# A change to a kernel

A Trainium2 kernel in raw Bass. Each change is traced through the code before it is run; then its result is given, and at the end why.

## The inputs

From the reference program:

~~~python
D_MODEL = 1024
BATCH = 1
SEQ = 512
DEPTH = 2
N_EVEN = (DEPTH + 1) // 2
N_ODD = DEPTH // 2
EPS = 1e-6
N_MOD = 6
ATTN_WIDTH = D_MODEL // 2
HEAD_DIM = 64
N_HEADS = ATTN_WIDTH // HEAD_DIM
Q_PER_KV = 4
N_KV_HEADS = N_HEADS // Q_PER_KV
KV_WIDTH = N_KV_HEADS * HEAD_DIM
WINDOW = 128
BLOCK = 128
CONV_WIDTH = D_MODEL - ATTN_WIDTH
CONV_K = 3
IN_WIDTH = ATTN_WIDTH + 2 * KV_WIDTH + 3 * CONV_WIDTH
SPLITS = (ATTN_WIDTH,
          ATTN_WIDTH + KV_WIDTH,
          ATTN_WIDTH + 2 * KV_WIDTH,
          ATTN_WIDTH + 2 * KV_WIDTH + CONV_WIDTH,
          ATTN_WIDTH + 2 * KV_WIDTH + 2 * CONV_WIDTH)
MIX_OUT_WIDTH = ATTN_WIDTH + CONV_WIDTH
POOL_SIZES = (2, 4, 8, 16)
N_POOL_GROUPS = len(POOL_SIZES)
POOL_GROUP = D_MODEL // N_POOL_GROUPS
N_EXPERTS = 16
N_EXPERT_GROUPS = 4
EXPERTS_PER_GROUP = N_EXPERTS // N_EXPERT_GROUPS
TOP_K = 2
EXPERT_FF = 256
kernel_name = "hybrid_swa_conv_pool_grouped_moe_adaln"
_drawn_inputs = setup_inputs
def setup_inputs(seed: int = 0) -> dict:
    key = jax.random.key(seed)
    ks = jax.random.split(key, 20)
    f32 = jnp.float32
    nrm = lambda k, shape, sc: jax.random.normal(k, shape, f32) * sc
    return {
        "x": nrm(ks[0], (BATCH, SEQ, D_MODEL), 1.0),
        "c": nrm(ks[1], (BATCH, D_MODEL), 1.0),
        "w_ada": nrm(ks[2], (DEPTH, D_MODEL, N_MOD * D_MODEL), 0.5 * D_MODEL ** -0.5),
        "b_ada": nrm(ks[3], (DEPTH, N_MOD * D_MODEL), 0.02),
        "norm_mix": 1.0 + nrm(ks[4], (DEPTH, D_MODEL), 0.05),
        "norm_ffn": 1.0 + nrm(ks[5], (DEPTH, D_MODEL), 0.05),
        "w_in": nrm(ks[6], (N_EVEN, D_MODEL, IN_WIDTH), D_MODEL ** -0.5),
        "w_out": nrm(ks[7], (N_EVEN, MIX_OUT_WIDTH, D_MODEL), MIX_OUT_WIDTH ** -0.5),
        "sinks": nrm(ks[8], (N_EVEN, N_HEADS), 0.5),
        "conv_w": nrm(ks[9], (N_EVEN, CONV_K, CONV_WIDTH), CONV_K ** -0.5),
        "w_pool": nrm(ks[10], (N_ODD, N_POOL_GROUPS, POOL_GROUP, POOL_GROUP), POOL_GROUP ** -0.5),
        "pool_scale": 1.0 + nrm(ks[11], (N_ODD, D_MODEL), 0.1),
        "w_router": nrm(ks[12], (D_MODEL, N_EXPERTS), D_MODEL ** -0.5),
        "b_router": nrm(ks[13], (N_EXPERTS,), 0.01),
        "w_gate": nrm(ks[14], (DEPTH, N_EXPERTS, D_MODEL, EXPERT_FF), D_MODEL ** -0.5),
        "w_up": nrm(ks[15], (DEPTH, N_EXPERTS, D_MODEL, EXPERT_FF), D_MODEL ** -0.5),
        "w_down": nrm(ks[16], (DEPTH, N_EXPERTS, EXPERT_FF, D_MODEL), EXPERT_FF ** -0.5),
        "norm_final": 1.0 + nrm(ks[17], (D_MODEL,), 0.05),
    }
def setup_inputs(seed=0):
    import zlib
    import numpy as np
    out = dict(_drawn_inputs(seed))
    spreads = {}
    factors = {'sinks': 3.131}
    for name, (base, spread) in spreads.items():
        noise = np.random.default_rng([zlib.crc32(name.encode()), seed]).standard_normal(out[name].shape)
        drawn = base * np.exp(spread * noise) if base else spread * noise
        out[name] = __import__('jax').numpy.asarray(drawn.astype(out[name].dtype))
    for name, factor in factors.items():
        out[name] = (out[name] * factor).astype(out[name].dtype)
    return out
~~~

## The kernel

This version passes the check below. Parts that the changes do not touch are left out, as marked.

~~~python
from contextlib import ExitStack
import concourse.bass as bass
from concourse import mybir
F32 = mybir.dt.float32
BF16 = mybir.dt.bfloat16
I32 = mybir.dt.int32
U32 = mybir.dt.uint32
ALU = mybir.AluOpType
ACT = mybir.ActivationFunctionType
AX = mybir.AxisListType
P = 128
SEQ, D = 512, 1024
T = SEQ // P
KD = D // P
LAYERS = 2
# ... lines 16 to 21 left out
HD, HEADS, KVH = 64, 8, 2
GH = HEADS // KVH
AW = HEADS * HD
K0, V0, B0, C0, X0 = AW, AW + 128, AW + 256, AW + 256 + 512, AW + 256 + 1024
CC = 4
E, EG, EPG, FF = 16, 4, 4, 256
NSLOT = 4
# ... lines 29 to 37 stand in the diff
    0, 128, 256, 512, 640, 768, 776, 792, 796, 797)
POOL_MAX = 16
M_IN, M_FIRST, M_WIDE, M_END = 0, P + POOL_MAX, P + POOL_MAX, 2 * (P + POOL_MAX)
def trunk(nc, x, c, w_ada, b_ada, norm_mix, norm_ffn, w_in, w_out, sinks, conv_w, w_pool, pool_scale,
          w_router, b_router, w_gate, w_up, w_down, norm_final, consts, pool_mats, out, mod_dram, xhat_dram, h_dram):
    ctx = ExitStack()
    with ctx:
        ctx.enter_context(nc.allow_non_contiguous_dma(reason="vectors of 1024 channels, 128k + p at partition p"))
        def sb(name, shape, dt=F32):
            return ctx.enter_context(nc.sbuf_tensor(name, shape, dt))
        def sem(name):
            return ctx.enter_context(nc.semaphore(name))
# ... lines 50 to 76 left out
        cst = sb("cst", [P, C_END])
        ident, before = cst[:, C_ID:C_ID + P], cst[:, C_BEF:C_BEF + P]
        ones = cst[:, C_ONE:C_ONE + P]
        WORK = 42 * 256
        work = sb("work", [P, WORK])
        at = [0]
        def take(n):
            at[0] += n
            assert at[0] <= WORK, at[0]
            return work[:, at[0] - n:at[0]]
# ... lines 87 to 94 left out
        at[0] = 0
# ... lines 96 to 103 left out
        at[0] -= 2 * D
# ... lines 105 to 107 left out
        tok_i = take(E).bitcast(U32)
        gslot = take(E)
        posm = take(T * E).rearrange("p (t e) -> p t e", t=T)
        rtab = take(T * E * TC // 2).bitcast(BF16).rearrange("p (t e c) -> p t e c", t=T, e=E)
        tab = take(2 * EPG * TC)
        ovtab = take(8)
        ovtok = take(1).bitcast(U32)
        ovgate = take(1)
        ovr = take(T * TC // 2).bitcast(BF16).rearrange("p (t c) -> p t c", t=T)
# ... lines 117 to 122 stand in the diff
        gmix = [gbc[:, :], acc[:, 0, :]]
        nfin = gmix[1]
        junk = work[:, 10 * D:10 * D + D // 2].bitcast(BF16)
        mixt = xu[:, 2 * D:4 * D].rearrange("p (b d) -> p b d", b=2)
        sel_tile = sb("sel_tile", [P, T * E], BF16)[:, :]
        cstb = sb("cstb", [P, 2 * P], BF16)
        sig_tile = sb("sig_tile", [P, T * E])[:, :]
# ... lines 130 to 143 left out
        flag = sb("flag", [P, LAYERS], I32)
        maxn = sb("maxn", [P, LAYERS])
        psA = ctx.enter_context(nc.psum_tensor("psA", [P, 1024], F32))
        ps2 = ctx.enter_context(nc.psum_tensor("ps2", [P, 512], F32))
        ps3 = ctx.enter_context(nc.psum_tensor("ps3", [P, 512], F32))
        ps4 = ctx.enter_context(nc.psum_tensor("ps4", [P, 512], F32))
        ps5 = ctx.enter_context(nc.psum_tensor("ps5", [P, 512], F32))
        psY = ctx.enter_context(nc.psum_tensor("psY", [P, 1024], F32))
        mix_ps = [psY, psY, psA, psY]
        pool_ps = [[ps2[:, :], ps3[:, :], ps4[:, :], ps5[:, :]],
                   [psA[:, 0:512], psA[:, 512:1024], psY[:, 0:512], psY[:, 512:1024]]]
        gu_ps = [ps3, ps4]
        tile_ps = [ps3, ps4]
        first_ps = [psY[:, 0:512], psY[:, 512:1024], psA[:, 0:512], psA[:, 512:1024], ps2[:, :], ps3[:, :]]
        const_in = sem("const_in")
        x_in = [sem(f"x_in{t}") for t in range(T)]
        c_in, small_in = sem("c_in"), sem("small_in")
        eps_ready, brow_clear = sem("eps_ready"), sem("brow_clear")
        ada_in = [sem(f"ada_in{b}") for b in range(ABUF)]
        bias_in = sem("bias_in")
        vrow_in, vcol_banked, condb_ready = sem("vrow_in"), sem("vcol_banked"), sem("condb_ready")
        first_in = [sem(f"first_in{q}{half}") for q in range(PAIRS - 1) for half in "ab"]
# ... lines 166 to 187 left out
        link_dve = sem("link_dve")
# ... lines 189 to 191 left out
        proj_act, proj_dve = sem("proj_act"), sem("proj_dve")
        scores_ready, scores_read = sem("scores_ready"), sem("scores_read")
        negmax_ready, exp_done = sem("negmax_ready"), sem("exp_done")
        rden_ready, prob_ready = sem("rden_ready"), sem("prob_ready")
        probT_banked, probT_ready = sem("probT_banked"), sem("probT_ready")
        att_banked, att_ready = sem("att_banked"), sem("att_ready")
        mix_banked = sem("mix_banked")
# ... lines 199 to 205 stand in the diff
        xg_in = [sem(f"xg_in{j}") for j in range(4)]
        xT_banked, xT_act, xT_dve = sem("xT_banked"), sem("xT_act"), sem("xT_dve")
        gu_done, sil_ready, hid_ready = sem("gu_done"), sem("sil_ready"), sem("hid_ready")
        hT_banked, hT_ready = sem("hT_banked"), sem("hT_ready")
        dn_done, y_ready = sem("dn_done"), sem("y_ready")
        y_out = [sem(f"y_out{j}") for j in range(2)]
        h_stored = sem("h_stored")
# ... lines 213 to 236 left out
        act_before = [sum(n in ACT_SIDE for n, _ in PROJ[:m]) for m in range(len(PROJ) + 1)]
        BESIDE = [([7], [8]), ([9], [10]), ([11], [12]), ([13], [14]), ([15], [16]), ([17], [])] + [([], [])] * 3
        LAG = 2
        PLACES = [5, 15] + [3, 3, 2] * 6 + [3, 2, 2, 2, 2, 1] + [0] * 3
        assert sum(PLACES) == NPC * KD
        def place_macs(i):
            at = sum(PLACES[:i])
            return range(at, at + PLACES[i])
        def place_totals(i):
            def summed(i):
                if i < 2:
                    return max(i, 0)
                return NPC if i == len(PLACES) - 1 else max(1, sum(PLACES[:i - LAG + 1]) // KD)
# ... lines 250 to 252 left out
        LOADS = {0: ("c", C0), KD: ("x", X0), KD + 4: ("b", B0)}
# ... lines 254 to 257 left out
        def loop_experts(eng, body, first=0):
            for e in range(4 * first):
                body(e, e % 4, e // 4)
            with eng.Fori(first, E // 4 - 1) as i:
                for j in range(4):
                    body(4 * i + j, j, i)
            for j in range(4):
                body(E - 4 + j, j, E // 4 - 1)
# ... lines 266 to 268 left out
        def overflow_sync(sp, l):
            sp.wait_ge(dn_done, HEAD + E * (l + 1))
            sp.wait_ge(flag_ready, l + 1)
            most = sp.value_load(flag[0:1, l:l + 1], min_val=0, max_val=SEQ)
# ... lines 273 to 289 left out
        def _(sp):
# ... lines 291 to 335 left out
            for n in range(NPC * KD):
                if n in LOADS:
                    name, at0 = LOADS[n]
                    dst = {"c": win_c, "x": win_x, "b": win_b}[name]
                    sp.dma_start(dst, wsrc[:, :, at0:at0 + 512]).then_inc(win_in[name], 16)
# ... lines 341 to 385 left out
        def _(pool):
# ... lines 387 to 409 left out
            for l in range(LAYERS):
# ... lines 411 to 426 left out
                def scatter(e):
# ... lines 428 to 430 left out
                    elif e:
                        pool.wait_ge(y_out[(e - 1) % 2], 16 * (l * E // 2 + (e - 1) // 2 + 1))
                    else:
                        pool.wait_ge(h_stored, 16 * T * (l + 1))
                    pool.indirect_dma_start(
                        out=h_dram[l], out_offset=bass.IndirectOffsetOnAxis(tok_i[:, e:e + 1], 0),
# ... lines 437 to 444 stand in the diff
                        out=xg[:, e % 4, :], out_offset=None, in_=xhat_dram[l],
                        in_offset=bass.IndirectOffsetOnAxis(tok_i[:, e:e + 1], 0),
                        bounds_check=SEQ - 1, oob_is_err=False).then_inc(xg_in[e % 4], 16)
                    if e >= 3:
                        scatter(e - 3)
                for e in range(E - 3, E):
# ... lines 451 to 453 left out
                pool.wait_ge(flag_ready, l + 1)
                most = pool.value_load(flag[0:1, l:l + 1], min_val=0, max_val=SEQ)
                bound, zero = pool.alloc_register(f"bound{l}"), pool.to_reg(0)
                with pool.If(most > P):
                    with pool.Fori(0, ROUNDS * E) as n:
# ... lines 459 to 466 left out
                        pool.indirect_dma_start(
                            out=h_dram[l], out_offset=bass.IndirectOffsetOnAxis(ovtok[:, 0:1], 0),
                            in_=yrow[:, 0, :], in_offset=None, bounds_check=bound, oob_is_err=False,
                            compute_op=ALU.add).then_inc(ov_out[l], 16)
        @block.scalar
        def _(act):
            alink = [0]
            def link(ins):
                alink[0] += 1
                ins.then_inc(link_act, 1)
                act.wait_ge(link_act, alink[0])
            act.sem_inc(hT_ready, HEAD)
            act.dma_start(craw[:, :], c[0].rearrange("(p k) -> p k", k=KD)).then_inc(c_in, 16)
            act.dma_start(cst[:, :], consts).then_inc(const_in, 16)
# ... lines 481 to 487 left out
            def ada_out(n):
# ... lines 489 to 492 left out
                act.activation(mrow[0:2 * 32, b, :], ps5[0:2 * 32, :], ACT.Copy).then_inc(row_copied, 1)
# ... lines 494 to 516 left out
            def first_rows(q):
# ... lines 518 to 520 left out
                act.activation(mrow[:, q % 2, :], ps5[:, :], ACT.Copy).then_inc(first_row, 1)
# ... lines 522 to 578 left out
            def empty_probT(u):
# ... lines 580 to 583 left out
                if b:
                    act.activation(probT[:, 0, :], ps2[:, :], ACT.Copy)
                act.activation(probT[:, 1, :], ps3[:, :], ACT.Copy).then_inc(probT_ready, 1)
            def empty_att(b):
                act.wait_ge(att_banked, KVH * (b + 1))
                act.activation(attnT[:, :, b * P:(b + 1) * P], ps4[:, :].rearrange("p (c s) -> p c s", c=4),
# ... lines 590 to 613 left out
            def expert_loop(l):
                def xT_half(e, j, i):
                    act.wait_ge(xT_banked, l * E + e + 1)
                    for k in range(KD // 2):
                        ins = act.activation(xgT[:, j % 2, k, :], turned_ps(e)[:, k * P:(k + 1) * P], ACT.Identity,
                                             scale=scl[:, 2 * l + 1, k:k + 1], bias=modc[:, 2 * l + 1, 0, k:k + 1])
                    ins.then_inc(xT_act, 1)
                def silu(e, j, i):
                    act.wait_ge(gu_done, l * E + e + 1)
                    act.activation(sil[:, j % 2, :], gu_ps[j % 2][:, 0:FF], ACT.Silu).then_inc(sil_ready, 1)
                def body(e, j, i):
                    static = isinstance(e, int)
                    if not static or e + 1 < E:
                        act.wait_ge(hid_ready, HEAD + l * E + e)
                        silu(e + 1, j + 1, i)
                    act.wait_ge(hT_banked, HEAD + l * E + e + 1)
                    act.wait_ge(dn_done, HEAD + l * E + e)
                    act.activation(hT.rearrange("p a s -> p (a s)"), ps2[:, 0:2 * P], ACT.Copy).then_inc(hT_ready, 1)
# ... lines 632 to 638 stand in the diff
                loop_experts(act, body)
                act.wait_ge(flag_ready, l + 1)
                most = act.value_load(flag[0:1, l:l + 1], min_val=0, max_val=SEQ)
                with act.If(most > P):
                    with act.Fori(0, ROUNDS * E) as n:
                        act.wait_ge(ov_xb[l], n + 1)
                        for k in range(KD):
                            ins = act.activation(xgT[:, 0, k, :], psA[:, k * P:(k + 1) * P], ACT.Identity,
                                                 scale=scl[:, 2 * l + 1, k:k + 1],
                                                 bias=modc[:, 2 * l + 1, 0, k:k + 1])
                        ins.then_inc(ov_xT[l], 1)
                        act.wait_ge(ov_gu[l], n + 1)
                        act.activation(sil[:, 0, :], ps3[:, 0:FF], ACT.Silu).then_inc(ov_sil[l], 1)
                        act.wait_ge(ov_hb[l], n + 1)
                        act.activation(hT.rearrange("p a s -> p (a s)"), ps2[:, 0:2 * P], ACT.Copy
                                       ).then_inc(ov_hT[l], 1)
            for l in range(LAYERS):
# ... lines 656 to 678 left out
                act.activation(sig_tile, ps2[:, 0:T * E], ACT.Sigmoid).then_inc(sig_ready, 1)
                expert_loop(l)
# ... lines 681 to 684 left out
        def _(dve):
            dlink = [0]
            def link(ins):
                dlink[0] += 1
                ins.then_inc(link_dve, 1)
                dve.wait_ge(link_dve, dlink[0])
            def ada_mul(n):
# ... lines 692 to 700 left out
                dve.scalar_tensor_tensor(total, adaw[:, n % ABUF, :], cond[:, k:k + 1], total if k else brow[:, :],
                                         ALU.mult, ALU.add).then_inc(mac_step, 1)
            def norm(s, t):
                dve.wait_ge(std_done, s * T + t + 1)
                link(dve.reciprocal(rstd[:, t:t + 1], rstd[:, t:t + 1]))
                dve.tensor_scalar(xhat[:, t, :], h[:, t, :], rstd[:, t:t + 1], None, ALU.mult
                                  ).then_inc(xhat_ready, 1)
            def scales(s):
                dve.wait_ge(modc_in[s], 16 if s == 2 else 32)
                dve.scalar_tensor_tensor(scl[:, s, :], modc[:, s, 1, :], 1.0, normc[:, s, :], ALU.add, ALU.mult
# ... lines 711 to 717 left out
            def first_bias():
                dve.wait_ge(vcol_banked, 1)
                dve.tensor_copy(modc[:, 0, :, :], ps4[:, 32:32 + 2 * KD].rearrange("p (a k) -> p a k", a=2))
                dve.tensor_copy(cvw[:, :, :], ps4[:, 32 + V_CONV:32 + V_ROWS].rearrange("p (j c) -> p j c", j=3))
                link(dve.tensor_copy(normc[:, 0:3:2, :],
                                     ps4[:, 32 + V_MIX:32 + V_CONV].rearrange("p (l k) -> p l k", l=2)))
            def first_pair(q):
                ks = slice(2 * q, 2 * q + 2)
                dve.wait_ge(first_col, q + 1)
                link(dve.tensor_tensor(modc[:, 0, :, ks], modc[:, 0, :, ks],
                                       ps4[:, 4 * q:4 * q + 4].rearrange("p (a k) -> p a k", a=2), ALU.add))
                dve.scalar_tensor_tensor(scl[:, 0, ks], modc[:, 0, 1, ks], 1.0, normc[:, 0, ks], ALU.add, ALU.mult
# ... lines 730 to 734 left out
                for k in range(2 * q, 2 * q + 2):
                    dve.tensor_scalar(uT[:, k, :], uT[:, k, :], scl[:, 0, k:k + 1], modc[:, 0, 0, k:k + 1],
                                      ALU.mult, ALU.add).then_inc(uT_ready, 1)
            def spread(s, t):
                dve.wait_ge(tile_banked, 2 * (s // 2 * T + t) + 2)
                for q in range(KD // 2):
                    k = KD // 2 + q
                    ins = dve.tensor_scalar(uT[:, k, t * P:(t + 1) * P], tile_ps[1][:, q * P:(q + 1) * P],
                                            scl[:, s, k:k + 1], modc[:, s, 0, k:k + 1], ALU.mult, ALU.add)
                ins.then_inc(uT_dve, 1)
            def mix_in(t):
                dve.wait_ge(mix_banked, t + 1)
                link(dve.tensor_tensor(mixt[:, t % 2, :], mix_ps[t][:, :], gmix[0], ALU.mult))
                dve.tensor_tensor(h[:, t, :], h[:, t, :], mixt[:, t % 2, :], ALU.add
                                  ).then_inc(h_ready, 1)
            def spread_pool(half):
                for q in (1, 3):
                    k = half * KD // 2 + q
                    dve.wait_ge(pool_banked, k + 1)
                    dve.tensor_scalar(pooled[:, k, :], pool_ps[half][q], scl[:, 2, k:k + 1], None, ALU.mult
                                      ).then_inc(pooled_dve, 1)
            def pool_in(half, t):
                dve.wait_ge(mix_banked, T + half * T + t + 1)
                part = h[:, t, half * 512:(half + 1) * 512]
                ins = dve.tensor_tensor(part, part, pool_ps[half][t], ALU.add)
# ... lines 760 to 766 left out
            dve.tensor_copy(condb, cond[:, :].unsqueeze(2).broadcast_to([P, KD, 32])).then_inc(condb_ready, 1)
# ... lines 768 to 786 left out
            link(dve.tensor_scalar(snk[:, 1, :], snk[:, 0, :], HD ** 0.5, None, ALU.mult))
            def empty(m):
# ... lines 789 to 793 left out
                if name == "x":
                    dve.wait_ge(proj_act, act_before[m])
                    ins = dve.tensor_tensor(cuT[:, i, :], cuT[:, i, :], bank, ALU.mult)
                    ins.then_inc(proj_dve, 1)
                    dve.wait_ge(proj_dve, m - act_before[m] + 1)
                    link(dve.tensor_scalar(convT[:, i, :], cuT[:, i, :], cvw[:, 2, i:i + 1], None, ALU.mult))
                    for back in (1, 2):
                        link(dve.scalar_tensor_tensor(convT[:, i, back:], cuT[:, i, 0:SEQ - back],
                                                      cvw[:, 2 - back, i:i + 1], convT[:, i, back:],
                                                      ALU.mult, ALU.add))
                else:
                    dve.tensor_tensor(convT[:, i, :], convT[:, i, :], bank, ALU.mult).then_inc(proj_dve, 1)
            def soften(u):
# ... lines 807 to 811 left out
                for g in range(GH):
                    slope = 2.0 ** (-8.0 * (HEAD_AT[kv][g] + 1) / HEADS)
                    ins = dve.scalar_tensor_tensor(prob[:, pb, g, lo:], cst[:, C_DIST + lo:C_DIST + 256],
                                                   -slope * HD ** 0.5, psA[:, g * 256 + lo:(g + 1) * 256],
                                                   ALU.mult, ALU.add)
                ins.then_inc(scores_read, 1)
                dve.wait_ge(scores_read, u + 1)
                link(dve.tensor_reduce(sm[:, pb, 0, :], prob[:, pb, :, lo:], AX.X, ALU.max))
                link(dve.tensor_tensor(sm[:, pb, 0, :], sm[:, pb, 0, :], snk[:, 1, kv * GH:(kv + 1) * GH], ALU.max))
                link(dve.tensor_scalar(sm[:, pb, 1, :], sm[:, pb, 0, :], -(HD ** -0.5), None, ALU.mult))
                dve.tensor_tensor(sm[:, pb, 5, :], sm[:, pb, 1, :], snk[:, 0, kv * GH:(kv + 1) * GH], ALU.add
                                  ).then_inc(negmax_ready, 1)
            def divide(u):
                pb = u % 2
                dve.wait_ge(exp_done, u + 1)
                link(dve.tensor_tensor(sm[:, pb, 2, :], sm[:, pb, 2, :], sm[:, pb, 3, :], ALU.add))
# ... lines 828 to 856 left out
            def tiny(n, at0):
                return small[:, at0:at0 + n]
# ... lines 859 to 864 left out
            gtt = tiny(256, 264)
            eqt = tiny(256, 520)
            rank = tiny(64, 776)
            sel = sel_tile
            ws = tiny(64, 904)
            wsum = tiny(4, 968)
# ... lines 871 to 876 stand in the diff
                link(dve.tensor_tensor(bia.rearrange("p (t e) -> p t e", t=T),
                                       sig_tile.rearrange("p (t e) -> p t e", t=T),
                                       brb[:, :].unsqueeze(1).broadcast_to([P, T, E]), ALU.add))
                b4 = bia.rearrange("p (g a i) -> p g a i", a=2, i=2)
                dve.tensor_tensor(pr[:, :, 0:2], b4[:, :, :, 0], b4[:, :, :, 1], ALU.add)
                dve.tensor_tensor(pr[:, :, 2:4], b3[:, :, 0:2], b3[:, :, 2:4], ALU.add)
                dve.tensor_tensor(pr[:, :, 4:5], b3[:, :, 0:1], b3[:, :, 3:4], ALU.add)
                link(dve.tensor_tensor(pr[:, :, 5:6], b3[:, :, 1:2], b3[:, :, 2:3], ALU.add))
                link(dve.tensor_reduce(gs, pr, AX.X, ALU.max))
                g3 = gs.rearrange("p (t g) -> p t g", t=T)
                v3 = ing.rearrange("p (t g) -> p t g", t=T)
                link(dve.tensor_reduce(gm, g3, AX.X, ALU.max))
                link(dve.tensor_tensor(v3, g3, gm.unsqueeze(2).broadcast_to([P, T, EG]), ALU.is_equal))
                link(dve.tensor_tensor(v3, v3, cst[:, C_FST:C_FST + EG].unsqueeze(1).broadcast_to([P, T, EG]),
                                       ALU.mult))
                link(dve.tensor_reduce(vmx, v3, AX.X, ALU.max))
                link(dve.tensor_tensor(v3, v3, vmx.unsqueeze(2).broadcast_to([P, T, EG]), ALU.is_equal))
                bj = b3.unsqueeze(2).broadcast_to([P, E, EPG, EPG])
                bi = b3.unsqueeze(3).broadcast_to([P, E, EPG, EPG])
                gt4 = gtt.rearrange("p (g i j) -> p g i j", i=EPG, j=EPG)
                eq4 = eqt.rearrange("p (g i j) -> p g i j", i=EPG, j=EPG)
                dve.tensor_tensor(gt4, bj, bi, ALU.is_gt)
                link(dve.tensor_tensor(eq4, bj, bi, ALU.is_equal))
                link(dve.tensor_tensor(eqt.rearrange("p (g q) -> p g q", q=16), eqt.rearrange("p (g q) -> p g q", q=16),
                                       cst[:, C_JLT:C_JLT + 16].unsqueeze(1).broadcast_to([P, E, 16]), ALU.mult))
                link(dve.tensor_tensor(gtt, gtt, eqt, ALU.add))
                link(dve.tensor_reduce(rank, gtt.rearrange("p (g j) -> p g j", j=EPG), AX.X, ALU.add))
                dve.scalar_tensor_tensor(sel.rearrange("p (g i) -> p g i", i=EPG),
                                         rank.rearrange("p (g i) -> p g i", i=EPG),
# ... lines 906 to 956 stand in the diff
                        ins = dve.tensor_scalar(xgT[:, j % 2, k, :], turned_ps(e)[:, k * P:(k + 1) * P],
                                                scl[:, 2 * l + 1, k:k + 1], modc[:, 2 * l + 1, 0, k:k + 1],
                                                ALU.mult, ALU.add)
                    ins.then_inc(xT_dve, 1)
                def times_up(e, j, i):
                    dve.wait_ge(sil_ready, l * E + e + 1)
                    dve.tensor_tensor(hid[:, j % 2, :], sil[:, j % 2, :], gu_ps[j % 2][:, FF:2 * FF], ALU.mult
                                      ).then_inc(hid_ready, 1)
                def body(e, j, i):
                    static = isinstance(e, int)
# ... lines 967 to 972 stand in the diff
                    dve.wait_ge(dn_done, HEAD + l * E + e + 1)
                    if not static or l * E + e >= 2:
                        dve.wait_ge(y_out[j % 2], 16 * (l * (E // 2) + 2 * i + j // 2))
                    for a in range(2):
                        ins = dve.scalar_tensor_tensor(yrow[:, j % 2, a * 512:(a + 1) * 512],
                                                       psY[:, a * 512:(a + 1) * 512], gslot[:, bass.ds(e, 1)],
                                                       gbc[:, a * 512:(a + 1) * 512], ALU.mult, ALU.mult)
# ... lines 980 to 988 stand in the diff
                dve.wait_ge(flag_ready, l + 1)
                most = dve.value_load(flag[0:1, l:l + 1], min_val=0, max_val=SEQ)
                with dve.If(most > P):
                    dve.wait_ge(y_out[1], 8 * E * (l + 1))
                    with dve.Fori(0, ROUNDS) as r:
                        dve.wait_ge(ov_link[l], HEAD + r * (1 + 2 * E))
                        dve.tensor_scalar(posm, posm, float(-P), None, ALU.add).then_inc(ov_link[l], 1)
                        with dve.Fori(0, E) as e:
# ... lines 997 to 999 left out
                            dve.tensor_copy(ovr, rtab[:, :, bass.ds(e, 1), :].rearrange("p t a c -> p t (a c)"))
                            dve.tensor_tensor(
                                onehot_ov, cst[:, C_SLOT:C_SLOT + P].unsqueeze(1).broadcast_to([P, T, P]),
                                posm[:, :, bass.ds(e, 1)].broadcast_to([P, T, P]),
                                ALU.is_equal).then_inc(ov_oh[l], 1)
                            dve.wait_ge(ov_tab[l], n + 1)
                            base = r * (1 + 2 * E) + 1 + 2 * e
                            dve.tensor_copy(ovtab[:, 0:TC], ps4[:, 0:TC]).then_inc(ov_link[l], 1)
                            dve.wait_ge(ov_link[l], HEAD + base + 1)
                            dve.scalar_tensor_tensor(ovtok, ovtab[:, 0:1], FAR, ovtab[:, 1:2], ALU.add, ALU.add)
                            dve.tensor_tensor(ovgate, ovtab[:, 2:3], ovtab[:, 3:4], ALU.add).then_inc(ov_link[l], 1)
                            dve.wait_ge(ov_link[l], HEAD + base + 2)
                            dve.tensor_tensor(ovgate, ovgate, ovtab[:, 4:5], ALU.add).then_inc(ov_idx[l], 1)
                            dve.wait_ge(ov_sil[l], n + 1)
                            dve.tensor_tensor(hid[:, 0, :], sil[:, 0, :], ps3[:, FF:2 * FF], ALU.mult
# ... lines 1015 to 1017 left out
                            for a in range(2):
                                ins = dve.scalar_tensor_tensor(yrow[:, 0, a * 512:(a + 1) * 512],
                                                               psY[:, a * 512:(a + 1) * 512], ovgate[:, 0:1],
                                                               gbc[:, a * 512:(a + 1) * 512], ALU.mult, ALU.mult)
                            ins.then_inc(ov_y[l], 1)
            for l in range(LAYERS):
                if l:
# ... lines 1025 to 1034 left out
                    norm(3, 0)
                    pool_in(1, 2)
                    norm(3, 1)
                    spread(3, 0)
                    pool_in(1, 3)
                    norm(3, 2)
                    spread(3, 1)
# ... lines 1042 to 1048 stand in the diff
                    link(dve.tensor_tensor(gmix[1], gmix[1], psc, ALU.mult))
                    w4 = wpool.rearrange("p (g c) n -> p g c n", c=2)
                    dve.tensor_tensor(w4, w4, gmix[1].rearrange("p (g n) -> p g n", g=4).unsqueeze(2)
                                      .broadcast_to([P, 4, 2, 256]), ALU.mult).then_inc(wpool_ready, 1)
            dve.wait_ge(nfin_in, 16)
            for t in range(T):
                dve.wait_ge(std_done, 4 * T + t + 1)
                link(dve.reciprocal(rstd[:, t:t + 1], rstd[:, t:t + 1]))
                dve.scalar_tensor_tensor(xhat[:, t, :], h[:, t, :], rstd[:, t:t + 1], nfin, ALU.mult, ALU.mult
                                         ).then_inc(out_ready, 1)
        @block.tensor
        def _(pe):
            def keep_clock(count, bank=psY[:, 0:512]):
                for _ in range(count):
                    pe.matmul(bank, ident, cst[:, 0:512], start=True, stop=True)
            def ada_total(n):
                pe.wait_ge(row_copied, n)
                pe.wait_ge(mac_step, (n + 1) * KD)
                for a in range(2):
                    ins = pe.matmul(ps5[a * 32:(a + 1) * 32, :], ones[:, 0:32], acc[:, n % 2, a * 512:(a + 1) * 512],
                                    start=True, stop=True)
                ins.then_inc(ada_sum, 1)
            def first_turn(t):
                pe.wait_ge(xhat_ready, t + 1)
                for half in range(2):
                    at0 = 2 * t + half
                    if at0 >= 6:
                        pe.wait_ge(uT_dve if half else uT_act, 1)
                    for q in range(KD // 2):
                        k = half * KD // 2 + q
                        ins = pe.transpose(first_ps[at0 % 6][:, q * P:(q + 1) * P], xhat[:, t, k * P:(k + 1) * P],
                                           ident)
                    ins.then_inc(uT_banked, 1)
            def first_strips(q):
                pe.wait_ge(first_row, q)
                for half in range(2):
                    pe.wait_ge(first_in[2 * (q % 3) + half], 64 if q == 3 else 32)
                    for s in range(4):
                        ins = pe.matmul(ps5[s * 32:(s + 1) * 32, :], condb[:, 4 * half + s, :],
# ... lines 1088 to 1090 left out
            def first_cols(q):
                pe.wait_ge(first_row, q + 1)
                for i in range(4):
                    ins = pe.matmul(ps4[:, 4 * q + i:4 * q + i + 1], mrow[:, q % 2, i * P:(i + 1) * P],
                                    cst[:, C_PICK:C_PICK + 1], start=True, stop=True)
                ins.then_inc(first_col, 1)
            def first_product(k, ms):
# ... lines 1098 to 1100 left out
                for m in ms:
# ... lines 1102 to 1107 left out
                    else:
                        at0 = K0 if name == "k" else i * P
                        ins = pe.matmul(first_ps[m], win_qkv[:, k, at0:at0 + P], uT[:, k, :], start=(k == 0),
# ... lines 1111 to 1142 left out
            def logits(s, t):
# ... lines 1144 to 1148 left out
                for k in range(KD):
                    ins = pe.matmul(ps2[:, t * E:(t + 1) * E], uT[:, k, t * P:(t + 1) * P], wr[:, k, :],
# ... lines 1151 to 1155 left out
            keep_clock(1, ps5[:, :])
            pe.wait_ge(vrow_in, 48)
            pe.transpose(ps4[:, 32:32 + V_ROWS], vrow[0:V_ROWS, :], ident[0:V_ROWS, 0:V_ROWS]).then_inc(vcol_banked, 1)
# ... lines 1159 to 1184 left out
            def scores(u):
# ... lines 1186 to 1192 left out
                for g in (0, 2, 1, 3):
                    odd, i = g // 2, g % 2
                    rows = slice(odd * HD, (odd + 1) * HD)
# ... lines 1196 to 1199 left out
            def turn_prob(u):
# ... lines 1201 to 1204 left out
                for kb in range(0 if b else 1, 2):
                    for g in range(GH):
                        ins = pe.transpose((ps3 if kb else ps2)[:, g * P:(g + 1) * P],
                                           prob[:, u % 2, g, kb * P:(kb + 1) * P], ident)
                ins.then_inc(probT_banked, 1)
            def attend(u):
# ... lines 1211 to 1214 left out
                for i in range(2):
                    for kb in range(0 if b else 1, 2):
                        for odd in range(2):
                            g = 2 * odd + i
                            dst = ps4[odd * HD:(odd + 1) * HD, (kv * 2 + i) * P:(kv * 2 + i + 1) * P]
# ... lines 1220 to 1274 left out
            def route(l):
                pe.wait_ge(sel_ready, l + 1)
                pe.wait_ge(cstb_ready, 1)
                for t in range(T + 1):
                    for q in range(min(t + 1, T)):
                        ins = pe.matmul(ps2[:, t * E:(t + 1) * E], cstb[:, 0:P] if q == t else cstb[:, P:2 * P],
                                        sel_tile[:, q * E:(q + 1) * E], start=(q == 0), stop=(q == min(t, T - 1)))
# ... lines 1282 to 1299 stand in the diff
                    if not isinstance(e, int) or l * E + e > 1:
                        done = l * E if isinstance(e, int) and e == 1 else l * E + e
                        pe.wait_ge(xT_act, done)
                        pe.wait_ge(xT_dve, done)
                    for k in range(KD):
                        ins = pe.transpose(turned_ps(e)[:, k * P:(k + 1) * P],
                                           xg[:, j % 4, :].rearrange("p (a k) -> p k a", k=KD)[:, k, :], ident)
# ... lines 1307 to 1310 left out
                    pe.wait_ge(gu_in[j % 4], 32 * (l * (E // 4) + i + 1))
                    for k in range(KD):
                        ins = pe.matmul(gu_ps[j % 2][:, :].rearrange("p (a f) -> p a f", a=2), xgT[:, j % 2, k, :],
                                        w_gu(j % 4)[:, :, k, :], start=(k == 0), stop=(k == KD - 1))
                    ins.then_inc(gu_done, 1)
                def body(e, j, i):
                    static = isinstance(e, int)
# ... lines 1318 to 1323 stand in the diff
                        ins = pe.transpose(ps2[:, q * P:(q + 1) * P],
                                           hid[:, j % 2, :].rearrange("p (a c) -> p c a", c=2)[:, q, :], ident)
                    ins.then_inc(hT_banked, 1)
                    if not static or e + 2 < E:
                        turn_in(e + 2, j + 2, i + (j + 2) // 4)
                    pe.wait_ge(hT_ready, HEAD + l * E + e + 1)
                    pe.wait_ge(y_ready, HEAD + l * E + e)
                    pe.wait_ge(dn_in[j], 16 * (l * (E // 4) + i + 1))
                    for a in range(2):
                        for q in range(2):
                            ins = pe.matmul(psY[:, a * 512:(a + 1) * 512], hT[:, q, :],
                                            w_dn(j)[:, q, a * 512:(a + 1) * 512], start=(q == 0), stop=(q == 1))
                    ins.then_inc(dn_done, 1)
                keep_clock(1)
# ... lines 1338 to 1344 stand in the diff
                with pe.If(most > P):
                    with pe.Fori(0, ROUNDS * E) as n:
                        pe.wait_ge(ov_oh[l], n + 1)
                        for t in range(T):
                            ins = pe.matmul(ps4[:, 0:TC], onehot_ov[:, t, :], ovr[:, t, :],
                                            start=(t == 0), stop=(t == T - 1))
                        ins.then_inc(ov_tab[l], 1)
# ... lines 1352 to 1363 left out
                        for q in range(2):
                            ins = pe.transpose(ps2[:, q * P:(q + 1) * P],
# ... lines 1366 to 1373 left out
            for l in range(LAYERS):
# ... lines 1375 to 1400 left out
                route(l)
                expert_loop(l)
_INS = ['x', 'c', 'w_ada', 'b_ada', 'norm_mix', 'norm_ffn', 'w_in', 'w_out', 'sinks', 'conv_w', 'w_pool', 'pool_scale',
        'w_router', 'b_router', 'w_gate', 'w_up', 'w_down', 'norm_final']
def _constants():
# ... lines 1406 to 1412 left out
    a[:, C_SLOT:C_SLOT + P] = p[None, :]
# ... lines 1414 to 1416 left out
    tok[:, :, 1] = P * np.arange(T)[None, :] - FAR
    a[:, C_TOK:C_TOK + 8] = tok.reshape(P, 8)
# ... lines 1419 to 1423 left out
def _pool_matrices():
# ... lines 1425 to 1427 left out
    for g in range(4):
# ... lines 1429 to 1431 left out
        first = np.where(inside, 1.0 / np.minimum(to + 1, w), 0.0) - (read == to)
        a[:, g, M_FIRST:M_FIRST + P] = first
# ... lines 1434 to 1457 left out
~~~

## The check

Each version is built for the chip and then run in the instruction-level simulator with its race detector on. The run must end, and the outputs must be finite and agree with the reference within bounds. A version can fail by a data race, a semaphore race, a deadlock, NaN or inf, wrong values, a read of memory that it has not written, or a refusal by the build. The simulator fills memory that was never written with NaN and refuses most reads of bytes that still belong to an earlier tile.

## Change 1, to the kernel above

~~~diff
--- before.py
+++ after.py
@@ -29,9 +29,11 @@
 FAR = 4096.0
 HEAD_AT = [[kv * GH + 2 * (g % 2) + g // 2 for g in range(GH)] for kv in range(KVH)]
 ATT_U = T * KVH
-TABLE = [(0,), (1,), (2, 3)]
+HOT = [(0, 1), (1, 4), (4, 8), (8, 12), (12, 16)]
+TABLE = [(0,), (1, 2, 3), (4, 5, 6, 7), (8, 12, 9, 13, 10, 14, 11, 15)]
 TABLES = len(TABLE)
-TC = 5
+PLACE_OF = {e: at for at, e in enumerate(sum(TABLE, ()))}
+TC, TOKC = 5, 2
 HEAD = 1
 ROUNDS = SEQ // P - 1
 C_ID, C_BEF, C_DIST, C_SLOT, C_ONE, C_TOK, C_JLT, C_FST, C_PICK, C_END = (
@@ -117,6 +119,8 @@
         onehot_ov = yrow[:, 1, 0:T * P // 2].bitcast(BF16).rearrange("p (t s) -> p t s", t=T)
         onehot = yrow.rearrange("p b d -> p (b d)").bitcast(BF16).rearrange(
             "p (b t e s) -> p b t e s", b=2, t=T, e=EPG)
+        def hot(e):
+            return onehot[:, e // EPG % 2, :, e % EPG, :]
         small = xgT.rearrange("p b k s -> p (b k s)")
         pooled = uT
         psc = aflat[:, ABUF * D - D:ABUF * D]
@@ -199,7 +203,7 @@
         logits_ready, sig_ready = sem("logits_ready"), sem("sig_ready")
         cstb_ready = sem("cstb_ready")
         sel_ready, pos_ready = sem("sel_ready"), sem("pos_ready")
-        onehot_ready = sem("onehot_ready")
+        onehot_ready, gates_ready, gates_banked = sem("onehot_ready"), sem("gates_ready"), sem("gates_banked")
         table_banked, table_ready = sem("table_banked"), sem("table_ready")
         flag_ready = sem("flag_ready")
         xg_clear = sem("xg_clear")
@@ -437,8 +441,9 @@
                         in_=yrow[:, e % 2, :], in_offset=None, bounds_check=SEQ - 1, oob_is_err=False,
                         compute_op=ALU.add).then_inc(y_out[e % 2], 16)
                 for e in range(E):
-                    if e % EPG == 0 and e // EPG < TABLES:
-                        pool.wait_ge(table_ready, l * TABLES + e // EPG + 1)
+                    for i in range(TABLES):
+                        if e == PLACE_OF[TABLE[i][0]]:
+                            pool.wait_ge(table_ready, l * TABLES + i + 1)
                     if e >= 4:
                         pool.wait_ge(xT_banked, l * E + e - 3)
                     pool.indirect_dma_start(
@@ -632,7 +637,7 @@
                     if not static or e + 2 < E:
                         act.wait_ge(gu_done, l * E + e + 1)
                         xT_half(e + 2, j, i)
-                act.wait_ge(onehot_ready, EG * l + 1)
+                act.wait_ge(gates_ready, l + 1)
                 xT_half(0, 0, 0)
                 xT_half(1, 1, 0)
                 silu(0, 0, 0)
@@ -871,6 +876,8 @@
             gate = tiny(64, 972)
             rest = tiny(64, 1036)
             def route(l):
+                tokc = cst[:, C_TOK:C_TOK + 8].rearrange("p (t c) -> p t c", t=T)
+                dve.tensor_copy(rtab[:, :, :, 0:2], tokc.unsqueeze(2).broadcast_to([P, T, E, 2]))
                 dve.wait_ge(sig_ready, l + 1)
                 b3 = bia.rearrange("p (g i) -> p g i", i=EPG)
                 pr = prs.rearrange("p (g c) -> p g c", c=6)
@@ -906,51 +913,56 @@
                                          2.0, ing.unsqueeze(2).broadcast_to([P, E, EPG]), ALU.is_lt, ALU.mult
                                          ).then_inc(sel_ready, 1)
                 dve.wait_ge(sel_ready, l + 1)
+                dve.wait_ge(pos_ready, l + 1)
+                sel3 = sel.rearrange("p (t e) -> p t e", t=T)
+                pos3 = ps2[:, 0:T * E].rearrange("p (t e) -> p t e", t=T)
+                link(dve.scalar_tensor_tensor(posm, pos3, 1.0, sel3, ALU.add, ALU.mult))
+                link(dve.tensor_scalar(posm, posm, -1.0, None, ALU.add))
+                one_hots(l, 0)
+                tokens(l, 0)
+                one_hots(l, 1)
+                tokens(l, 1)
+                dve.tensor_reduce(maxn[:, l:l + 1], ps2[:, T * E:T * E + E], AX.X, ALU.max)
                 link(dve.tensor_tensor(ws, sig_tile, sel, ALU.mult))
+                dve.tensor_copy(flag[:, l:l + 1], maxn[:, l:l + 1]).then_inc(flag_ready, 1)
                 ws3 = ws.rearrange("p (t e) -> p t e", t=T)
                 link(dve.tensor_reduce(wsum, ws3, AX.X, ALU.add))
                 link(dve.reciprocal(wsum, wsum))
                 gt3 = gate.rearrange("p (t e) -> p t e", t=T)
                 rs3 = rest.rearrange("p (t e) -> p t e", t=T)
                 link(dve.tensor_tensor(gt3, ws3, wsum.unsqueeze(2).broadcast_to([P, T, E]), ALU.mult))
-                tokc = cst[:, C_TOK:C_TOK + 8].rearrange("p (t c) -> p t c", t=T)
-                dve.tensor_copy(rtab[:, :, :, 0:2], tokc.unsqueeze(2).broadcast_to([P, T, E, 2]))
                 link(dve.tensor_copy(rtab[:, :, :, 2], gt3))
                 link(dve.tensor_tensor(rs3, gt3, rtab[:, :, :, 2], ALU.subtract))
                 link(dve.tensor_copy(rtab[:, :, :, 3], rs3))
                 link(dve.tensor_tensor(rs3, rs3, rtab[:, :, :, 3], ALU.subtract))
-                link(dve.tensor_copy(rtab[:, :, :, 4], rs3))
-                dve.wait_ge(pos_ready, l + 1)
-                sel3 = sel.rearrange("p (t e) -> p t e", t=T)
-                pos3 = ps2[:, 0:T * E].rearrange("p (t e) -> p t e", t=T)
-                dve.tensor_reduce(maxn[:, l:l + 1], ps2[:, T * E:T * E + E], AX.X, ALU.max)
-                link(dve.scalar_tensor_tensor(posm, pos3, 1.0, sel3, ALU.add, ALU.mult))
-                dve.tensor_copy(flag[:, l:l + 1], maxn[:, l:l + 1]).then_inc(flag_ready, 1)
-                link(dve.tensor_scalar(posm, posm, -1.0, None, ALU.add))
-                def one_hots(g):
-                    if g >= 2:
-                        dve.wait_ge(table_banked, l * TABLES + g - 1)
-                    dve.tensor_tensor(
-                        onehot[:, g % 2], cst[:, C_SLOT:C_SLOT + P].unsqueeze(1).unsqueeze(1).broadcast_to(
-                            [P, T, EPG, P]),
-                        posm[:, :, g * EPG:(g + 1) * EPG].unsqueeze(3).broadcast_to([P, T, EPG, P]),
-                        ALU.is_equal).then_inc(onehot_ready, 1)
-                def table(i):
-                    n = len(TABLE[i]) * EPG
-                    cols = slice(TABLE[i][0] * EPG, TABLE[i][0] * EPG + n)
-                    t3 = tab[:, 0:n * TC].rearrange("p (e c) -> p e c", c=TC)
-                    dve.wait_ge(table_banked, l * TABLES + i + 1)
-                    link(dve.tensor_copy(tab[:, 0:n * TC], (ps4 if i == 1 else ps5)[:, 0:n * TC]))
-                    dve.scalar_tensor_tensor(tok_i[:, cols], t3[:, :, 0], FAR, t3[:, :, 1], ALU.add, ALU.add)
-                    link(dve.tensor_tensor(gslot[:, cols], t3[:, :, 2], t3[:, :, 3], ALU.add))
-                    dve.tensor_tensor(gslot[:, cols], gslot[:, cols], t3[:, :, 4], ALU.add).then_inc(table_ready, 1)
-                    dve.wait_ge(table_ready, l * TABLES + i + 1)
-                one_hots(0)
-                table(0)
-                one_hots(1)
-                table(1)
-                return one_hots, table
-            def expert_loop(l, one_hots, table):
+                dve.tensor_copy(rtab[:, :, :, 4], rs3).then_inc(gates_ready, 1)
+            def one_hots(l, i):
+                if i == 3:
+                    dve.wait_ge(gates_banked, 2 * l + 1)
+                e0, e1 = HOT[i]
+                dve.tensor_tensor(
+                    onehot[:, e0 // EPG % 2, :, e0 % EPG:e0 % EPG + e1 - e0],
+                    cst[:, C_SLOT:C_SLOT + P].unsqueeze(1).unsqueeze(1).broadcast_to([P, T, e1 - e0, P]),
+                    posm[:, :, e0:e1].unsqueeze(3).broadcast_to([P, T, e1 - e0, P]),
+                    ALU.is_equal).then_inc(onehot_ready, 1)
+            def tokens(l, i):
+                n = len(TABLE[i])
+                at0 = PLACE_OF[TABLE[i][0]]
+                t3 = tab[:, 0:n * TOKC].rearrange("p (e c) -> p e c", c=TOKC)
+                dve.wait_ge(table_banked, l * TABLES + i + 1)
+                link(dve.tensor_copy(tab[:, 0:n * TOKC], ps5[:, at0 * TOKC:(at0 + n) * TOKC]))
+                dve.scalar_tensor_tensor(tok_i[:, at0:at0 + n], t3[:, :, 0], FAR, t3[:, :, 1], ALU.add, ALU.add
+                                         ).then_inc(table_ready, 1)
+                dve.wait_ge(table_ready, l * TABLES + i + 1)
+            def gates(l, half):
+                n = E // 2
+                cols = slice(half * n, half * n + n)
+                t3 = tab[:, 0:n * 3].rearrange("p (e c) -> p e c", c=3)
+                dve.wait_ge(gates_banked, 2 * l + half + 1)
+                link(dve.tensor_copy(tab[:, 0:n * 3], ps5[:, 64 + half * 3 * n:64 + (half + 1) * 3 * n]))
+                link(dve.tensor_tensor(gslot[:, cols], t3[:, :, 0], t3[:, :, 1], ALU.add))
+                link(dve.tensor_tensor(gslot[:, cols], gslot[:, cols], t3[:, :, 2], ALU.add))
+            def expert_loop(l):
                 def xT_half(e, j, i):
                     dve.wait_ge(xT_banked, l * E + e + 1)
                     for k in range(KD // 2, KD):
@@ -967,6 +979,9 @@
                     if not static or e + 1 < E:
                         dve.wait_ge(hT_banked, HEAD + l * E + e)
                         times_up(e + 1, j + 1, i)
+                    if static and e == 0:
+                        tokens(l, 3)
+                        gates(l, 1)
                     if not static or e + 2 < E:
                         dve.wait_ge(gu_done, l * E + e + 1)
                         xT_half(e + 2, j, i)
@@ -980,9 +995,11 @@
                     ins.then_inc(y_ready, 1)
                 xT_half(0, 0, 0)
                 xT_half(1, 1, 0)
-                one_hots(2)
-                one_hots(3)
-                table(2)
+                one_hots(l, 2)
+                tokens(l, 2)
+                one_hots(l, 3)
+                gates(l, 0)
+                one_hots(l, 4)
                 times_up(0, 0, 0)
                 dve.wait_ge(gbc_in, 16 * (2 * l + 2))
                 loop_experts(dve, body, first=1)
@@ -1042,7 +1059,8 @@
                     norm(3, 3)
                     spread(3, 2)
                     spread(3, 3)
-                expert_loop(l, *route(l))
+                route(l)
+                expert_loop(l)
                 if l == 0:
                     dve.wait_ge(gbc_in, 16 * 3)
                     dve.wait_ge(wpool_in, 48)
@@ -1282,18 +1300,23 @@
                 ins.then_inc(pos_ready, 1)
                 pe.wait_ge(row_copied, NPC)
                 for i in range(2):
-                    table(l, i)
-            def table(l, i):
-                if i == 2:
-                    pe.wait_ge(table_ready, l * TABLES + 1)
-                for n, g in enumerate(TABLE[i]):
-                    pe.wait_ge(onehot_ready, l * EG + g + 1)
-                    for e in range(EPG):
-                        at0 = (len(TABLE[i]) * e + n) * TC
-                        for t in range(T):
-                            ins = pe.matmul((ps4 if i == 1 else ps5)[:, at0:at0 + TC], onehot[:, g % 2, t, e, :],
-                                            rtab[:, t, g * EPG + e, :], start=(t == 0), stop=(t == T - 1))
+                    token_table(l, i)
+            def token_table(l, i):
+                pe.wait_ge(onehot_ready, l * len(HOT) + (len(HOT) if i == TABLES - 1 else i + 1))
+                for e in TABLE[i]:
+                    at0 = PLACE_OF[e] * TOKC
+                    for t in range(T):
+                        ins = pe.matmul(ps5[:, at0:at0 + TOKC], hot(e)[:, t, :], rtab[:, t, e, 0:TOKC],
+                                        start=(t == 0), stop=(t == T - 1))
                 ins.then_inc(table_banked, 1)
+            def gate_table(l, half):
+                pe.wait_ge(gates_ready, l + 1)
+                for e in sum(TABLE[3:] if half else TABLE[:3], ()):
+                    at0 = 64 + PLACE_OF[e] * 3
+                    for t in range(T):
+                        ins = pe.matmul(ps5[:, at0:at0 + 3], hot(e)[:, t, :], rtab[:, t, e, TOKC:TC],
+                                        start=(t == 0), stop=(t == T - 1))
+                ins.then_inc(gates_banked, 1)
             def expert_loop(l):
                 def turn_in(e, j, i):
                     pe.wait_ge(xg_in[j % 4], 16 * (l * (E // 4) + i + 1))
@@ -1318,6 +1341,9 @@
                     if not static or e + 1 < E:
                         pe.wait_ge(hid_ready, HEAD + l * E + e)
                         first_product(e + 1, j + 1, i + (j + 1) // 4)
+                    if static and e == 0:
+                        token_table(l, 3)
+                        gate_table(l, 1)
                     pe.wait_ge(hid_ready, HEAD + l * E + e + 1)
                     pe.wait_ge(hT_ready, HEAD + l * E + e)
                     for q in range(2):
@@ -1338,7 +1364,8 @@
                 turn_in(0, 0, 0)
                 turn_in(1, 1, 0)
                 first_product(0, 0, 0)
-                table(l, 2)
+                token_table(l, 2)
+                gate_table(l, 0)
                 loop_experts(pe, body)
                 pe.wait_ge(flag_ready, l + 1)
                 most = pe.value_load(flag[0:1, l:l + 1], min_val=0, max_val=SEQ)
~~~

### Trace

1. The diff in order.
 - Constants: `HOT` has five ranges, `TABLE` has four tuples of experts (so `TABLES` = 4), `PLACE_OF` maps expert to column, and `TOKC` = 2.
 - `hot(e)` is a view into `onehot`, which lies in `yrow`. Semaphores `gates_ready` and `gates_banked` are new.
 - Pool waits on `table_ready` at four places. ACT waits on `gates_ready` before `xT_half(0)`.
 - DVE `route`: the copy into `rtab[..., 0:2]` moves to the front, positions and tokens come before gates, and `maxn` and `flag` move.
 - DVE helpers are `one_hots(l, i)`, `tokens` and `gates`. `tokens(l, 3)` and `gates(l, 1)` go into the body under `static and e == 0`.
 - PE: `token_table` and `gate_table` all write `ps5`. The last pair goes into the PE body under `static and e == 0`.

2. Does the column order still agree with the weights? The old last table used `at0 = (len(TABLE[i]) * e + n) * TC` with groups 2 and 3, giving experts 8, 12, 9, 13, 10, 14, 11, 15 at columns 8 to 15. The new tuple lists the same order. Columns 0 to 7 hold experts 0 to 7 in both versions, so `tok_i` and `gslot` keep their meaning.

3. PSUM ranges: token columns run from 0 to 31 and gate columns from 64 to 64 + 48 = 112 in `ps5`. `gates(l, 0)` reads 64 to 88 and `gates(l, 1)` reads 88 to 112. These match `64 + PLACE_OF[e] * 3`. `tab` has 40 words. Tokens need at most 16 and gates need 24, so both fit.

4. Are one-hots overwritten before use? `onehot` has two halves of four experts. `HOT[3]` = (8, 12) reuses half 0 and waits for `gates_banked` ≥ 2l+1. That count follows `token_table(l, 2)` and `gate_table(l, 0)` on PE, the last readers of experts 0 to 7. `HOT[4]` = (12, 16) reuses half 1 later on the same DVE queue, behind the same wait. `rtab[..., 2:5]` is complete at `gates_ready`, and PE waits for that. The overwrite is ordered.

5. Does ACT overwrite `small` (a view of `xgT`) too early? `ws`, `gate` and `rest` lie there. Their last reader is `dve.tensor_copy(rtab[:, :, :, 4], rs3).then_inc(gates_ready, 1)`, and ACT waits for l+1. The chain before it is linked. This closes.

6. `maxn` now reads `ps2` after `tokens(l, 1)`. PE next writes `ps2` in the hidden-row transposes, behind `hid_ready`, which needs `times_up(0)` later on the DVE queue. The read is earlier. The copy into `flag` is separated from `maxn` by the linked `ws` operation, whose wait stands between them. The Trainium skill's VectorE page ("VectorE: DVE Perf Modes") says one intervening DVE operation or a semaphore removes the stale read. This closes too.

7. Bank use of `ps5`. `tokens(l, 0)` copies out with a link before `one_hots(l, 1)`, so `token_table(l, 1)` cannot overlap that read. `tokens(l, 1)` likewise precedes `one_hots(l, 2)`. After `token_table(l, 2)`, however, PE goes straight on to `gate_table(l, 0)`, whose `gates_ready` was raised back in `route`. DVE wakes on `table_banked` = 4l+3 and reads `ps5[:, 8:16]` while PE writes `ps5[:, 64:88]`. The bytes are disjoint, but the bank and quadrants are the same. The PSUM page ("PSUM — Partial Sum Buffer") calls a simultaneous pair of this kind a collision. No printed wait separates them. Whether the two meet depends on timing, so this is a possible fault.

8. Does the check treat an unordered same-bank pair as a failure by itself? The base code has a similar shape: `first_pair(q)` reads `ps4[:, 4q:4q+4]`, while `first_cols(q+1)` writes the next four columns after waiting on ACT's `first_row`. Lines 1098 to 1100 and 1159 to 1184 are left out, so that comparison decides nothing. The possible fault remains open.

9. Pool counts for layer 0: `table_ready` ≥ 1 at e = 0, 2 at e = 1, 3 at e = 4, 4 at e = 8. The fourth increment comes only from `tokens(l, 3)`, which first waits for `table_banked` ≥ 4.

10. Who raises `table_banked` to 4? Tables 0 and 1 come from PE `route`, table 2 from before the loop. The fourth is the call guarded by `if static and e == 0:` in the PE body, with `static = isinstance(e, int)`. Is that guard ever true on PE? The call is `loop_experts(pe, body)`, so `first` = 0. In `loop_experts`, `for e in range(4 * first)` then has no trips. Next, `with eng.Fori(first, E // 4 - 1) as i` covers i = 0, 1, 2 with `body(4 * i + j, j, i)`. There `i` is the runtime loop value, so e is an expression and not an int. The final static calls are e = 12, 13, 14, 15. Experts 0 to 3 therefore go through the runtime loop, `static` is False for them, and the guard never holds. Neither `token_table(l, 3)` nor `gate_table(l, 1)` is emitted on PE.

11. Does DVE emit the matching waits? Its call is `loop_experts(dve, body, first=1)`. Here `range(4)` gives static e = 0, 1, 2, 3, and then Fori runs over 1 and 2. At e = 0 the guard holds, so `tokens(l, 3)` and `gates(l, 1)` are emitted. The two engines disagree.

12. Layer 0 by hand. PE raises `table_banked` to 1, 2 and 3, and `gates_banked` to 1. DVE passes `tokens(0, 2)`, `one_hots(0, 3)`, `gates(0, 0)`, `one_hots(0, 4)` and `times_up(0)`. In body 0 it does `times_up(1)` and then waits for `table_banked` ≥ 4. PE finishes `first_product(1)`, turns the hidden rows of expert 0, turns in expert 2 and runs the down product. It raises `dn_done`, and needs `xT_dve` for expert 2 and `y_ready` for later trips. DVE can supply neither, since it stands before `xT_half(2)` and `y_ready`. PE stops, ACT stops behind it, and Pool stops behind DVE. The next PE increment of `table_banked` is in layer 1's route, beyond the stuck loop. No other printed line raises that semaphore.

13. Forecast: the missing PE calls are certain on every schedule and stop layer 0 in its first expert trips. The shared bank in step 7 comes earlier, but it needs an overlap in time and touches disjoint bytes, so it ranks second. The version is expected to hang with DVE waiting on `table_banked` for a fourth table that PE never makes.

Verdict before the run: it deadlocks (chance of passing: 3 in 100).

### Result

The version failed with a data race.

~~~text
PsumBankConflict: PSUM bank conflict (core 0): DVE READ(ps5) and the earlier PE WRITE(ps5) both use PSUM bank 5, partitions 0-31, and nothing orders them: the earlier instruction is PE instruction #638 and engine DVE is only synchronized with PE instructions through #613.
Prior Instruction I-3906 :  PE Matmult out=[dt.float32@ps5_set+82:[[512, 128], [1, 3]]] in=[dt.bfloat16@work_set+19168:[[21504, 128], [1, 3]], dt.bfloat16@work_set+14592:[[21504, 128], [1, 128]]] start_tensor_calc=True stop_tensor_calc=False tile_size=(128, 128) tile_position=(0, 0) 
Current Instruction I-2309 : DVE TensorCopy wait:S[table_banked]>=3 out=[dt.float32@work_set+9728:[[10752, 128], [1, 8]]] in=[dt.float32@ps5_set+8:[[512, 128], [1, 8]]]  update:S[link_dve]++1
~~~

## Trying a fix

Step 7 found it: the DVE copy of `ps5` from column 8 needs only `table_banked` >= 3, while PE #638 writes column 82 in `gate_table(l, 0)`. Gates must await `table_ready`, for both halves. Steps 10 to 12 hold too: PE needs `first=1`.

~~~diff
--- before.py
+++ after.py
@@ -1312,4 +1312,5 @@
             def gate_table(l, half):
                 pe.wait_ge(gates_ready, l + 1)
+                pe.wait_ge(table_ready, l * TABLES + TABLES - 1 + half)
                 for e in sum(TABLE[3:] if half else TABLE[:3], ()):
                     at0 = 64 + PLACE_OF[e] * 3
@@ -1367,5 +1368,5 @@
                 token_table(l, 2)
                 gate_table(l, 0)
-                loop_experts(pe, body)
+                loop_experts(pe, body, first=1)
                 pe.wait_ge(flag_ready, l + 1)
                 most = pe.value_load(flag[0:1, l:l + 1], min_val=0, max_val=SEQ)
~~~

`table_ready` reaches 4l+3 and 4l+4 only after the linked `ps5` copies, so neither gate table can meet a token read. `onehot_ready` at 5l+5 already follows `gates(l, 0)`. With `first=1` PE emits the fourth table after `first_product(1)`, which DVE needs for `times_up(1)`, so no cycle appears. The remaining risk is the unprinted `turned_ps` with static numbers, and the earlier `rtab` copy in layer 1; both look small. Chance of passing: 85 in 100.

The patched version passed the check.

The pass confirms that the two edits together are enough; the patched version was not run on a chip. The patch cures the fault: the new wait orders each gate table after the token read of the same bank. It gives up the overlap of that read, and of the `tok_i` arithmetic, with the gate matmuls. A wait on `gates_banked` in `tokens` for i ≥ 2 was another place. No run tested the second half's wait or `first=1` alone.

## Why change 1 failed

The check requires an order between two engines' accesses to the same PSUM bank and partitions, so disjoint columns do not help, and a count raised by the token table's last matmul covers no PE write issued after it.

The old kernel put table 1 in `ps4` and held table 2 with `if i == 2: pe.wait_ge(table_ready, l * TABLES + 1)`. In the printed lines, no further table write to a bank followed a table's increment until that table was read.

A chip is exposed too. The PSUM page says a TensorE write and a VectorE read in one bank and quadrant at once raise `PSUM_COLLISION` and mostly give wrong data, even at disjoint columns. It needs overlap in time (not run).

The trace in hindsight. Step 7 found the exact pair, `tokens(l, 2)` against `gate_table(l, 0)`, but left it at "this is a possible fault" because whether the two meet "depends on timing". Step 13 then ranked it below the hang, since "it needs an overlap in time and touches disjoint bytes".

The missing order is itself certain: no wait separates the two on any schedule. The check fails a version by "a data race", so overlap was not needed. Both instructions also come before `loop_experts`, hence before any hang. Step 8 asked the deciding question and left it open.

Steps 10 to 12 hold on the printed code. The hang itself was never seen in a run, because the race ended the run first. The patched version removes it with `loop_experts(pe, body, first=1)`.

To carry over. When a change lets TensorE write more columns of a PSUM bank after the increment that releases a VectorE or ScalarE read of that bank, look for a wait between the two by bank and quadrant. If none exists, rank it as an ordering fault met at that point in the program, whatever the columns or timing.
